# A change to a kernel

A Trainium2 kernel in Tile. Each change is traced through the code before it is run; then its result is given, and at the end why.

## The inputs

From the reference program:

~~~python
D_MODEL = 1024
BATCH = 1
SEQ = 1024
DEPTH = 2
CHUNK = 64
N_AB = (DEPTH + 1) // 2
N_C = DEPTH // 2
RMS_EPS = 1e-6
RG_WIDTH = D_MODEL
RG_BLOCKS = 16
RG_BLOCK = RG_WIDTH // RG_BLOCKS
RG_CONV = 4
RG_C = 8.0
HG_HEADS = 8
HG_DK = D_MODEL // HG_HEADS
HG_DV = D_MODEL // HG_HEADS
HG_KW = HG_HEADS * HG_DK
HG_VW = HG_HEADS * HG_DV
AB_SPLITS = (RG_WIDTH, RG_WIDTH, HG_KW, HG_KW, HG_VW, HG_VW)
AB_IN = sum(AB_SPLITS)
AB_OUT = RG_WIDTH + HG_VW
RW_HEAD = 64
RW_HEADS = D_MODEL // RW_HEAD
RW_WIDTH = RW_HEADS * RW_HEAD
RW_DECAY_LORA = 64
RW_AAA_LORA = 64
RW_GN_EPS = 64e-5
kernel_name = "hybrid_rglru_hgrn2_rwkv7_trunk"
_first_inputs = setup_inputs
_narrow_inputs = setup_inputs
~~~

The reference program's inputs, by name, type and shape:

~~~text
x: float32 [1, 1024, 1024]
pre_norm: float32 [2, 1024]
post_norm: float32 [2, 1024]
ab_w_in: float32 [1, 1024, 6144]
ab_w_out: float32 [1, 2048, 1024]
rg_conv_w: float32 [1, 4, 1024]
rg_conv_b: float32 [1, 1024]
rg_w_a: float32 [1, 16, 64, 64]
rg_b_a: float32 [1, 1024]
rg_w_x: float32 [1, 16, 64, 64]
rg_b_x: float32 [1, 1024]
rg_lambda: float32 [1, 1024]
hg_lower_bounds: float32 [3, 1024]
hg_out_norm: float32 [1, 128]
rw_mu: float32 [1, 6, 1024]
rw_w_in: float32 [1, 4, 1024, 1024]
rw_w_out: float32 [1, 1024, 1024]
rw_w0: float32 [1, 1024]
rw_w1: float32 [1, 1024, 64]
rw_w2: float32 [1, 64, 1024]
rw_a0: float32 [1, 1024]
rw_a1: float32 [1, 1024, 64]
rw_a2: float32 [1, 64, 1024]
rw_k_k: float32 [1, 1024]
rw_k_a: float32 [1, 1024]
rw_r_k: float32 [1, 16, 64]
rw_ln_w: float32 [1, 1024]
rw_ln_b: float32 [1, 1024]
~~~

## The kernel

This version passes the check below. Parts that the changes do not touch are left out, as marked.

~~~python
from contextlib import ExitStack
import concourse.bass as bass
import concourse.tile as tile
from concourse import mybir
from concourse.masks import make_identity
F32 = mybir.dt.float32
F32R = mybir.dt.float32r
U8 = mybir.dt.uint8
AF = mybir.ActivationFunctionType
ALU = mybir.AluOpType
AX = mybir.AxisListType
PSUM = bass.MemoryType.PSUM
DRAM = bass.MemoryType.DRAM
P = 128
S = 1024
D = 1024
KT = D // P
HALF = 512
EPS = 1e-6
GN_EPS = 64e-5
KAPPA = 0.6065306597126334
VECS = ["pre0", "pre1", "cw0", "cw1", "cw2", "cw3", "cb", "ba", "bx", "lam", "lb0", "lb1", "lb2",
        "mu0", "mu1", "mu2", "mu3", "mu4", "mu5", "w0", "a0", "kk", "ka", "rk"]
VIDX = {n: i * KT for i, n in enumerate(VECS)}
NV = len(VECS) * KT
class Steps:
    def __init__(self, gen, parts):
        self.gen, self.parts = gen, parts
    def __next__(self):
        return next(self.gen)
class Net:
    def __init__(self, tc, ctx, a, out):
        self.tc, self.nc, self.ctx, self.a, self.out = tc, tc.nc, ctx, a, out
        self.const = ctx.enter_context(tc.tile_pool(name="const", bufs=1))
        self.dram = ctx.enter_context(tc.tile_pool(name="dram", bufs=1, space=DRAM))
        self.psx = ExitStack()
        self.psd = self.psx.enter_context(self.pool("psd", 4, space=PSUM))
        self.pss = self.psx.enter_context(self.pool("pss", 4, space=PSUM))
        self.dps = lambda: self.psd.tile([P, HALF], F32, name="mm")
        self.consts()
        self.mgd = self.dram.tile([2 * KT, P, S], F32, name="mgd")
        self.x1d = self.dram.tile([S, D], F32, name="x1d")
# ... lines 43 to 47 left out
        self.u1ctx = ExitStack()
# ... lines 49 to 59 left out
    def pool(self, name, bufs, **kw):
        return self.tc.tile_pool(name=name, bufs=bufs, reuse_waits="tile", **kw)
    def consts(self):
        nc, c = self.nc, self.const
        self.ident = c.tile([P, P], F32, name="ident")
        make_identity(nc, self.ident)
        self.vec = c.tile([P, NV], F32, name="vec")
        nc.sync.dma_start(out=self.vec, in_=self.a["vec"])
        self.mhalf = c.tile([P, 64], F32, name="mhalf")
        nc.vector.memset(self.mhalf, -0.5)
        self.gnorm = c.tile([P, 1], F32, name="gnorm")
        nc.sync.dma_start(out=self.gnorm, in_=self.a["gnorm"])
    def v(self, name, e):
        i = VIDX[name] + e
        return self.vec[:, i:i + 1]
    def mask_from(self, pool, tmp, name, shape, conds):
# ... lines 76 to 79 left out
        m = tmp.tile([P, n], F32, name="mask_f")
# ... lines 81 to 87 left out
        u = pool.tile([P, n], U8, name=name)
        nc.vector.tensor_copy(u, m)
        return u
    def weights(self, cx, name, units, bufs):
        self.wp = cx.enter_context(self.pool(name, bufs))
        self.order, self.ahead = list(units), None
    def load_unit(self):
        nc, i = self.nc, self.order.pop(0)
        parts = []
        for h in range(2):
            w = self.wp.tile([P, 1024], F32, name="w", bufs=2)
            nc.gpsimd.dma_start(out=w, in_=self.a["W"][i, :, h * 1024:(h + 1) * 1024])
            hi = self.wp.tile([P, 1024], F32R, name="wh")
            nc.scalar.copy(hi, w)
            lo = self.wp.tile([P, 1024], F32R, name="wl")
            nc.gpsimd.tensor_sub(lo, w, hi.bitcast(F32))
            parts.append((hi, lo))
        return parts
    def unit(self):
        w = self.ahead or self.load_unit()
        self.ahead = self.load_unit() if self.order else None
        return w
    def split(self, x, hi, lo, eng=None):
        self.nc.scalar.copy(hi, x)
        (eng or self.nc.vector).tensor_sub(lo, x, hi.bitcast(F32))
    def dense_t2(self, w, e, uh, ul, th):
        nc = self.nc
        ps = self.psd.tile([P, HALF], F32, name="mm")
# ... lines 116 to 125 left out
    def dense_t(self, *args):
        g = self.dense_t2(*args)
        try:
            while True:
                next(g)
        except StopIteration as e:
            return e.value
    def dense_n(self, w, uh, ul, tt):
        nc = self.nc
        ps = self.dps()[:, 0:256]
        sl = slice(tt % 4 * P, (tt % 4 + 1) * P)
        for k in range(KT):
            a, b = uh[tt // 4][k][:, sl], ul[tt // 4][k][:, sl]
            c = slice(k % 4 * 256, (k % 4 + 1) * 256)
            h, l = w[k // 4][0][:, c], w[k // 4][1][:, c]
            nc.tensor.matmul(ps, lhsT=a, rhs=h, start=(k == 0), stop=False)
            nc.tensor.matmul(ps, lhsT=a, rhs=l, start=False, stop=False)
            nc.tensor.matmul(ps, lhsT=b, rhs=h, start=False, stop=(k == KT - 1))
        return ps
    def rstd(self, pool, ss, n, scale, eps):
        nc = self.nc
        r = pool.tile([P, n], F32, name="rstd")
        nc.gpsimd.tensor_scalar(r, ss, scale, eps, ALU.mult, ALU.add)
        nc.gpsimd.tensor_tensor(r, r, self.mhalf[:, 0:n], ALU.pow)
        return r
    def rstd2(self, pool, ss, n, scale, eps):
        nc = self.nc
        v, r, t = (pool.tile([P, n], F32, name=f"{k}{n}") for k in ("rv", "rr", "rt"))
        nc.vector.tensor_scalar(v, ss, scale, eps, ALU.mult, ALU.add)
        nc.scalar.activation(r, v, AF.Sqrt)
        nc.vector.reciprocal(r, r)
        nc.vector.tensor_mul(t, r, r)
        nc.vector.scalar_tensor_tensor(t, t, -0.5, v, ALU.mult, ALU.mult)
        nc.vector.scalar_tensor_tensor(r, t, 1.5, r, ALU.add, ALU.mult)
        return r
    def norm_rows(self, pool, x, sq):
        nc = self.nc
        ss = pool.tile([P, 1], F32, name="ss")
        nc.scalar.activation(sq, x, AF.Square, accum_out=ss)
        return self.rstd(pool, ss, 1, 1.0 / D, EPS)
    def layer0(self):
        tc, nc, a = self.tc, self.nc, self.a
        with ExitStack() as cx:
# ... lines 169 to 171 left out
            u3 = lambda n: [up.tile([P, KT, HALF], F32R, name=n) for _ in range(2)]
            uh3, ul3 = u3("uh"), u3("ul")
            uh, ul = ([[t[:, k, :] for k in range(KT)] for t in u] for u in (uh3, ul3))
            with ExitStack() as c2:
                xp = c2.enter_context(self.pool("xp", 3))
                gain = xp.tile([P, D], F32, name="gain", bufs=1)
                for tt in range(8):
                    x = xp.tile([P, D], F32, name="x")
# ... lines 180 to 182 left out
                    sq = xp.tile([P, D], F32, name="sq", bufs=2)
# ... lines 184 to 186 left out
                    for kh in range(2):
                        ps = self.pss.tile([P, 4, P], F32, name="sm")
# ... lines 189 to 197 left out
    def hgrn(self, cx, uh, ul):
# ... lines 199 to 203 left out
        lb = c.tile([P, KT], F32, name="lb")
        olb = c.tile([P, KT], F32, name="olb")
        e = [c.tile([P, KT], F32, name=f"lbe{i}") for i in range(3)]
        l = [self.vec[:, VIDX[f"lb{i}"]:VIDX[f"lb{i}"] + KT] for i in range(3)]
        mx = c.tile([P, KT], F32, name="lbm")
# ... lines 209 to 220 left out
        for b in (1, 2, 4, 8, 16):
# ... lines 222 to 224 left out
            lev[b] = c.tile([P, 256], U8, name=f"m_l{b}")
# ... lines 226 to 228 left out
        def dense():
            for j in range(4):
                VG = []
                for name in ("V", "G"):
                    w = self.unit()
                    VG.append([big.tile([P, 4, 256], F32, name=name) for _ in range(2)])
                    for tt in range(8):
# ... lines 236 to 239 left out
                        else:
                            sg = hp.tile([P, 256], F32, name="sg")
# ... lines 242 to 247 left out
                for th in range(2):
                    tr = []
                    for hd in range(2):
                        hh = 2 * j + hd
                        pq = yield from self.dense_t2(wq, hd, uh, ul, th)
                        sg = hp.tile([P, HALF], F32, name="sgq")
                        nc.scalar.activation(sg, pq, AF.Sigmoid)
                        Q = hp.tile([P, HALF], F32, name="Q", bufs=4)
                        nc.vector.tensor_mul(Q, pq, sg)
                        pf = yield from self.dense_t2(wf, hd, uh, ul, th)
                        F = hp.tile([P, HALF], F32, name="F", bufs=4)
                        nc.scalar.activation(F, pf, AF.Sigmoid)
                        nc.vector.tensor_scalar(F, F, olb[:, hh:hh + 1], lb[:, hh:hh + 1], ALU.mult, ALU.add)
                        K = hp.tile([P, HALF], F32, name="K", bufs=4)
# ... lines 262 to 266 left out
        for _ in dense():
# ... lines 268 to 272 left out
    def advance(gens):
        try:
            next(gens[0])
        except StopIteration:
            gens.pop(0)
    def hgrn_half(self, hp, stp, th, tr, st, diag, lev):
        nc = self.nc
        ST, tot = [], []
        for Q, F, K, V, G, row in tr:
            S_ = hp.tile([P, 4, P], F32, name="ST", bufs=4)
            nc.gpsimd.memset(S_, 0.0)
            ps = self.pss.tile([P, 4, P], F32, name="sm")
# ... lines 285 to 292 left out
        for b in (1, 2, 4, 8, 16, 32, 64):
            n = 64 // b
            for i, (Q, F, K, V, G, row) in enumerate(tr):
                Qv = Q.rearrange("p (c n two b) -> p c n two b", c=4, two=2, b=b)
                ps = self.pss.tile([P, 4, 64], F32, name="sm")
# ... lines 298 to 317 left out
            for i, (Q, F, K, V, G, row) in enumerate(tr):
                N = 4 * n
# ... lines 320 to 326 left out
                nt = hp.tile([P, N], F32, name=f"tot{b}")
# ... lines 328 to 330 left out
        for i, (Q, F, K, V, G, row) in enumerate(tr):
            ps = self.pss.tile([P, 4, P], F32, name="sm")
            for c in range(4):
                nc.tensor.transpose(ps[:, c, :], K[:, c * P:(c + 1) * P], self.ident)
            KN = hp.tile([P, 4, P], F32, name="KN")
            nc.scalar.copy(KN, ps)
            pz = self.pss.tile([P, 4, P], F32, name="sm")
            for c in range(4):
                nc.tensor.matmul(pz[:, c, :], lhsT=KN[:, c, :], rhs=V[:, c, :], start=True, stop=True)
            po = self.pss.tile([P, 4, P], F32, name="sm")
            s = st[i]
            for c in range(4):
# ... lines 343 to 345 left out
                ns = stp.tile([P, P], F32, name=f"st{i}")
# ... lines 347 to 353 left out
            sq = hp.tile([P, 4, P], F32, name="sqo")
            nc.scalar.activation(sq, po, AF.Square)
            ms = hp.tile([P, 4], F32, name="ms")
            nc.vector.tensor_reduce(ms, sq, AX.X, ALU.add)
            r = self.rstd(hp, ms, 4, 1.0 / P, EPS)
            OG = sq
# ... lines 360 to 362 left out
            ps = self.pss.tile([P, 4, P], F32, name="sm")
            for c in range(4):
                nc.tensor.transpose(ps[:, c, :], OG[:, c, :], self.ident)
            M = hp.tile([P, HALF], F32, name="sgq")
            nc.scalar.mul(M, ps.rearrange("p c t -> p (c t)"), self.gnorm)
            nc.sync.dma_start(out=self.mgd[row, :, th * HALF:(th + 1) * HALF], in_=M)
    def rglru(self, cx, uh, ul):
# ... lines 370 to 372 left out
        t = [sp.tile([P, KT], F32, name=f"sp{i}") for i in range(4)]
# ... lines 374 to 386 left out
        cneg = c.tile([P, KT], F32, name="cneg")
        cpos = c.tile([P, KT], F32, name="cpos")
# ... lines 389 to 392 left out
        for nm in ("rg_w_a", "rg_w_x"):
            w = sp.tile([P, KT, P], F32, name="bd_" + nm)
# ... lines 395 to 400 left out
        for j in range(4):
# ... lines 402 to 404 left out
            for e2 in range(2):
                e = 2 * j + e2
                XP = rp.tile([P, 4 + S], F32, name="XP", bufs=2)
                nc.gpsimd.memset(XP[:, 0:4], 0.0)
                for th in range(2):
                    ps = self.dense_t(wx, e2, uh, ul, th)
                    nc.scalar.copy(XP[:, 4 + th * HALF:4 + (th + 1) * HALF], ps)
                    xc = rp.tile([P, HALF], F32, name="xc")
# ... lines 413 to 419 left out
                    for i, bn in ((0, "ba"), (1, "bx")):
                        ps = self.pss.tile([P, HALF], F32, name="sm")
                        nc.tensor.matmul(ps, lhsT=bd[i][:, e, :], rhs=xc, start=True, stop=True)
                        gt = rp.tile([P, HALF], F32, name=f"gate{i}")
# ... lines 424 to 427 left out
            for e2 in range(2):
                for th in range(2):
                    ps = self.dense_t(wg, e2, uh, ul, th)
                    sg = rp.tile([P, HALF], F32, name="sgr")
# ... lines 432 to 435 left out
            for e, th, xc, gr, gi in inst:
                T = rp.tile([P, HALF], F32, name="T")
                nc.scalar.activation(T, gr, AF.Tanh, scale=cpos[:, e:e + 1])
                nc.scalar.activation(gr, gr, AF.Exp, scale=cneg[:, e:e + 1])
                a2 = rp.tile([P, HALF], F32, name="a2")
# ... lines 441 to 445 left out
            for (e, th, xc, gr, gi), T, sg in zip(inst, Ws, gs):
                nc.scalar.activation(T, T, AF.Sqrt)
                nc.vector.tensor_mul(xc, xc, T)
                H = rp.tile([P, HALF], F32, name="H", bufs=2)
# ... lines 450 to 454 left out
    def out0(self, cx):
        tc, nc, a = self.tc, self.nc, self.a
        up = self.u1pool
        self.ut = [up.tile([P, 1 + S], F32, name="ut") for _ in range(KT)]
# ... lines 459 to 462 left out
        mp = cx.enter_context(self.pool("mg", 16))
        rp = cx.enter_context(self.pool("rows", 1))
        self.mt = rp
        post = rp.tile([P, D], F32, name="post", bufs=1)
        nc.sync.dma_start(out=post, in_=a["rows"][0:1, :].broadcast_to([P, D]))
        for th in range(2):
            mh, ml = {}, {}
            for kg in order:
                for k4 in range(4):
                    k = kg * 4 + k4
                    m = mp.tile([P, HALF], F32, name="m", bufs=2)
                    nc.sync.dma_start(out=m, in_=self.mgd[k, :, th * HALF:(th + 1) * HALF])
                    mh[k] = mp.tile([P, HALF], F32R, name="mh")
                    ml[k] = mp.tile([P, HALF], F32R, name="ml")
                    self.split(m, mh[k], ml[k])
            Y = [rp.tile([P, D], F32, name="Y", bufs=4) for _ in range(4)]
            for dh in range(2):
                ps = [self.psd.tile([P, HALF], F32, name="mm") for _ in range(4)]
# ... lines 481 to 494 left out
            for t4 in range(4):
                tt = th * 4 + t4
                y = Y[t4]
                x = rp.tile([P, D], F32, name="xr")
                nc.sync.dma_start(out=x, in_=a["x"][tt * P:(tt + 1) * P, :])
                sq = rp.tile([P, D], F32, name="sq1")
# ... lines 501 to 506 left out
            for k in range(KT):
                ps = self.pss.tile([P, HALF], F32, name="sm")
# ... lines 509 to 514 left out
    def mix(self, p, k, th, out):
        nc = self.nc
        o = 1 + th * HALF
        u, sh = self.ut[k][:, o:o + HALF], self.ut[k][:, o - 1:o - 1 + HALF]
        nc.scalar.mul(out, u, self.omu[:, p * KT + k:p * KT + k + 1])
        nc.vector.scalar_tensor_tensor(out, sh, self.v(f"mu{p}", k), out, ALU.mult, ALU.add)
    def mix_parts(self, mp, p, th, eng=None):
        parts = [], []
        def steps():
            for k in range(KT):
                for x, n in zip(parts, "hl"):
                    x.append(mp.tile([P, HALF], F32R, name=f"x{n}{th}"))
                m = self.mt.tile([P, HALF], F32, name="mix", bufs=2)
                self.mix(p, k, th, m)
                self.split(m, parts[0][k], parts[1][k], eng)
                yield
        return Steps(steps(), parts)
    def mixes(self, mp, p, th, eng=None):
        hi = [mp.tile([P, HALF], F32R, name=f"xh{th}") for _ in range(KT)]
        lo = [mp.tile([P, HALF], F32R, name=f"xl{th}") for _ in range(KT)]
        for k in range(KT):
            m = self.mt.tile([P, HALF], F32, name="mix", bufs=2)
            self.mix(p, k, th, m)
            self.split(m, hi[k], lo[k], eng)
        return hi, lo
    def layer1_consts(self):
        nc, c = self.nc, self.const
        self.egc = c.tile([P, 16, KT], F32, name="egc")
        self.bon = c.tile([P, 8, 2, KT], F32, name="bon")
        self.omu = c.tile([P, 6 * KT], F32, name="omu")
# ... lines 545 to 547 left out
        self.hw0, self.ha0, self.hka, self.omka = (c.tile([P, KT], F32, name=n) for n in ("hw0", "ha0", "hka", "omka"))
# ... lines 549 to 552 left out
    def layer1_proj(self):
        tc, nc, a = self.tc, self.nc, self.a
        dt = lambda n, s: self.dram.tile(s, F32, name=n)
# ... lines 556 to 564 left out
        both = lambda x, y: ((x[0], y[0]), (x[1], y[1]))
        with ExitStack() as cx:
            self.weights(cx, "wp2", range(32, 48), 4)
            mp = cx.enter_context(self.pool("mx", KT))
            with ExitStack() as c2:
                lp = c2.enter_context(self.pool("lora", 1))
                l2 = lp.tile([P, D], F32, name="l2")
                nc.sync.dma_start(out=l2, in_=a["lora2"])
                LT = lp.tile([P, S], F32, name="LT")
                with ExitStack() as c3:
                    self.mt = c3.enter_context(self.pool("mt", 2))
                    l1 = self.mt.tile([P, KT, P], F32, name="l1", bufs=1)
                    nc.sync.dma_start(out=l1, in_=a["lora1"])
                    hi, lo = both(self.rmix, self.mixes(mp, 0, 1))
                    def receptance(w, j, th):
                        for e2 in range(2):
                            ps = self.dense_t(w, e2, hi, lo, th)
                            o = self.mt.tile([P, HALF], F32, name="r")
                            nc.scalar.copy(o, ps)
                            nc.sync.dma_start(out=self.rd[2 * j + e2, :, th * HALF:(th + 1) * HALF], in_=o)
# ... lines 585 to 589 left out
                    for th in range(2):
                        sl = slice(th * HALF, (th + 1) * HALF)
                        ps = [self.pss.tile([P, HALF], F32, name="sm") for _ in range(2)]
                        for k in range(KT):
                            for i in range(2):
                                r = slice(i * 64, (i + 1) * 64)
                                m = self.mt.tile([P, HALF], F32, name="mix")
# ... lines 597 to 608 left out
                with ExitStack() as c3:
                    kp = c3.enter_context(self.pool("kp", 2))
                    self.sel = kp.tile([P, 2], F32, name="sel", bufs=1)
                    nc.vector.memset(self.sel, 0.0)
                    nc.vector.memset(self.sel[0:64, 0:1], 1.0)
                    nc.vector.memset(self.sel[64:128, 1:2], 1.0)
                    rks = kp.tile([P, KT, 2], F32, name="rks", bufs=1)
# ... lines 616 to 619 left out
                    cst = kp.tile([P, 8, 64], F32, name="cst", bufs=1)
                    nc.gpsimd.memset(cst, 1.0)
                    nc.gpsimd.memset(cst[:, :, 0:1], 0.0)
                    self.rks, self.cst, self.LT, self.l2 = rks, cst, LT, l2
                    self.psd = c3.enter_context(self.pool("psd2", 3, space=PSUM))
                    self.pss = c3.enter_context(self.pool("pss2", 2, space=PSUM))
                    run = []
                    advance = lambda: [g for g in run if next(g, True) is None]
                    order = [(j, th) for j in range(2) for th in range(2)] + [(2, 0), (3, 0), (2, 1), (3, 1)]
                    w, self.mt, self.vgb = {}, kp, 2
                    v0, v1 = (self.mix_parts(mp, 2, th, nc.gpsimd) for th in range(2))
                    for j, th in order:
                        if j not in w:
                            w[j] = self.unit()
                        for e2 in range(2):
                            e = 2 * j + e2
                            pk = self.dense_t(w[j], e2, hi, lo, th)
                            R = kp.tile([P, HALF], F32, name="R", bufs=3)
                            nc.sync.dma_start(out=R, in_=self.rd[e, :, th * HALF:(th + 1) * HALF])
                            run.append(self.prep(kp, e, th, pk, R))
                            run = advance()
                            if j > 1 and th == 1:
                                next(v0), next(v0)
                    vh, vl = both(v0.parts, v1.parts)
                    vw = self.unit()
                    for tt in range(4):
                        run = advance()
                        self.vpiece(vw, vh, vl, 0, tt)
                        next(v1), next(v1)
            self.chain_phase(cx, mp, vh, vl, vw)
    def vpiece(self, w, hi, lo, j, tt):
        nc = self.nc
        ps = self.dense_n(w, hi, lo, tt)
        rs, cs = slice(tt * P, (tt + 1) * P), slice(j * 256, (j + 1) * 256)
        vo = self.mt.tile([P, 2, 256], F32, name="vg", bufs=self.vgb)
        o, vb = vo[:, 0], vo[:, 1]
        nc.scalar.copy(o, ps)
        for g in range(4):
            gs = slice(g * 64, (g + 1) * 64)
            nc.scalar.mul(vb[:, gs], ps[:, gs], self.bon[:, tt, j // 2, (j % 2) * 4 + g:(j % 2) * 4 + g + 1])
        nc.sync.dma_start(out=self.vd[rs, :, cs], in_=vo)
    def gpiece(self, w, hi, lo, j, tt):
        nc = self.nc
        ps = self.dense_n(w, hi, lo, tt)
        rs, cs = slice(tt * P, (tt + 1) * P), slice(j * 256, (j + 1) * 256)
        o = self.mt.tile([P, 2, 256], F32, name="vg", bufs=self.vgb)[:, 0]
        nc.scalar.activation(o, ps, AF.Sigmoid)
        nc.vector.tensor_mul(o, ps, o)
        nc.sync.dma_start(out=self.gd[rs, cs], in_=o)
    def chain_phase(self, cx, mp, hi, lo, w):
        nc, a = self.nc, self.a
        both = lambda x, y: ((x[0], y[0]), (x[1], y[1]))
        self.mp = mp
        self.psb = cx.enter_context(self.pool("psb", 1, space=PSUM))
        self.nd = 0
        def dps():
            self.nd += 1
            return self.bank("pd" if self.nd % 2 else "pe")
        self.dps = dps
        self.big = big = cx.enter_context(self.pool("cb", 1))
        self.cc = [cx.enter_context(self.pool("cc0", 1))]
        self.mt, self.vgb = cx.enter_context(self.pool("mt2", 2)), 3
        ivx = ExitStack()
        self.iv = ivx.enter_context(self.pool("iv", 2))
        self.invert_consts()
        self.merges = []
        self.solves = [self.solve_pairs(i) for i in (0, 2, 4, 6)]
        self.SV, self.YTc, self.G, self.Y, self.yd = {}, {}, {}, {}, self.dram.tile([16, P, HALF], F32, name="yd")
        for j in range(4):
            w = self.unit() if j else w
            for tt in range(0 if j else 4, 8):
                self.vpiece(w, hi, lo, j, tt)
                self.background(5)
                if j == 3 and tt == 4:
                    g0 = self.mixes(mp, 3, 0, nc.gpsimd)
        g1 = self.mixes(mp, 3, 1, nc.gpsimd)
        self.u1ctx.close()
        self.cc.append(cx.enter_context(self.pool("cc1", 1, side="right")))
        hi, lo = both(g0, g1)
        self.chain_consts()
        self.values(0)
        nc.gpsimd.memset(self.SV[0][0:64, 0], 0.0)
        nc.gpsimd.memset(self.SV[0][64:128, 1], 0.0)
        for _ in self.gram(0):
            pass
        self.dps = lambda: self.bank("po")
        def gates():
            for j in range(4):
                w = self.unit()
                for tt in range(8):
                    self.gpiece(w, hi, lo, j, tt)
                    yield
        def output():
            for tt in range(8):
                yield from self.project(tt)
        self.fill = gates()
        for ch in range(16):
            if ch == 8:
                while self.solves or self.merges:
                    self.background(8)
                ivx.close()
                self.gp = cx.enter_context(self.pool("gp", 2))
                self.output_consts()
                self.W = {}
            if ch == 9:
                self.turn(0)
                self.turn(1)
                self.fill = output()
            if ch + 1 < 16:
                self.values(ch + 1)
                gr = self.gram(ch + 1)
            else:
                gr = iter(())
            for i, _ in enumerate(self.chain(ch)):
                self.background(6)
                next(gr, None)
                if ch > 0:
                    next(self.fill, None)
                if ch == 8 and i < 2:
                    self.norm(i)
                if ch == 8 or ch == 9 and i < 2:
                    self.output_weight(ch - 8, i) if ch == 8 else (self.output_weight(1, 2 * i), self.output_weight(1, 2 * i + 1))
            for _ in gr:
                pass
        self.norm(15)
        self.turn(15)
        for _ in self.fill:
            pass
    def background(self, n):
        for _ in range(n):
            if not self.solves:
                break
            if next(self.solves[0], True) is not None:
                self.solves.pop(0)
        for g in self.merges[:2]:
            if next(g, True) is not None:
                self.merges.remove(g)
    def solve_pairs(self, i):
        for _ in zip(self.invert(i), self.invert(i + 1)):
            yield
        self.merges += [self.merge(ch) for ch in range(2 * i, 2 * i + 4)]
    def output_weight(self, dh, i):
        nc = self.nc
        w = self.wp.tile([P, 1024], F32, name="w", bufs=2)
        nc.gpsimd.dma_start(out=w, in_=self.a["W"][48 + i // 2 * 2 + dh, :, i % 2 * 1024:(i % 2 + 1) * 1024])
        for q in range(2):
            hi = self.mp.tile([P, HALF], F32R, name=f"xh{dh}")
            lo = self.mp.tile([P, HALF], F32R, name=f"xl{dh}")
            self.split(w[:, q * HALF:(q + 1) * HALF], hi, lo, nc.gpsimd)
            self.W[2 * i + q, dh] = hi, lo
    def prep(self, kp, e, th, pk, R):
        nc = self.nc
# ... lines 772 to 775 left out
        t = lambda n, **kw: kp.tile([P, HALF], F32, name=n, **kw)
        c3 = lambda x: x.rearrange("p (c t) -> p c t", t=64)
        pw = self.pss.tile([P, HALF], F32, name="l")
        nc.tensor.matmul(pw, lhsT=l2[0:64, es], rhs=LT[0:64, sl], start=True, stop=True)
        pa = self.pss.tile([P, HALF], F32, name="l")
        nc.tensor.matmul(pa, lhsT=l2[64:128, es], rhs=LT[64:128, sl], start=True, stop=True)
        KK, SQ = t("KK"), t("SQ")
        nc.scalar.activation(SQ, pk, AF.Square, scale=self.v("kk", e))
        SG, IC = t("SG"), t("IC", bufs=3)
# ... lines 785 to 787 left out
        pn = self.pss.tile([P, 4, 2], F32, name="n", bufs=1)
        for q in range(4):
            nc.tensor.matmul(pn[:, q, :], lhsT=SQ[:, q * P:(q + 1) * P], rhs=self.sel, start=True, stop=True)
        KP = t("KP")
        nc.scalar.activation(KP, IC, AF.Identity, scale=self.hka[:, e:e + 1], bias=self.omka[:, e:e + 1])
        GC = t("GC", bufs=3)
# ... lines 794 to 796 left out
        rn = kp.tile([P, 4, 2], F32, name="rn")
        nc.vector.tensor_scalar(rn, pn, 1e-24, None, ALU.max)
        nc.vector.reciprocal(rn, rn)
        E1 = kp.tile([P, 8, 65], F32, name="E1")
# ... lines 801 to 805 left out
        pr = self.pss.tile([P, HALF], F32, name="n", bufs=1)
        for q in range(4):
            for h in range(2):
                nc.tensor.matmul(pr[64 * h:64 * h + 64, q * P:(q + 1) * P],
                                 lhsT=rn[:, q, h:h + 1].broadcast_to([P, 64]), rhs=self.ident, start=True, stop=True)
        nc.vector.scalar_tensor_tensor(IC, IC, 1.0, KK, ALU.add, ALU.mult)
        BT = IC
        nc.vector.scalar_tensor_tensor(BT, IC, 0.5, E2, ALU.mult, ALU.mult)
        AR = kp.tile([P, 8, P], F32, name="AR", bufs=2)
        nc.vector.tensor_mul(AR[:, :, 64:128], c3(R), E1[:, :, 1:65])
        RK = R
# ... lines 817 to 823 left out
        ps = self.pss.tile([P, 8, 64], F32, name="s")
# ... lines 825 to 828 left out
        pb = self.pss.tile([P, 4, 2], F32, name="s")
        for q in range(4):
            nc.tensor.matmul(pb[:, q, :], lhsT=RK[:, q * P:(q + 1) * P], rhs=rks[:, e, :], start=True, stop=True)
        nc.vector.tensor_copy(self.bon[:, th * 4:(th + 1) * 4, :, e], pb)
        AB = kp.tile([P, 8, 64], F32, name="AB")
        nc.scalar.copy(AB, ps)
        nc.sync.dma_start(out=self.ard[cs, :, e, :].rearrange("c p t -> p c t"), in_=AR)
        for x, o in ((BT, (0, 64)), (KTt, (64, 0))):
# ... lines 837 to 846 left out
    def invert_consts(self):
        nc, iv = self.nc, self.iv
        self.YT = [iv.tile([P, KT, 64], F32, name=f"YT{i}", bufs=1) for i in range(2)]
        for t in self.YT:
            nc.gpsimd.memset(t, 0.0)
        self.YI = iv.tile([P, 8, 48], F32, name="YI", bufs=1)
        nc.gpsimd.memset(self.YI, 0.0)
        for d in range(2):
            for r in range(8):
                nc.gpsimd.memset(self.YI[64 * d:64 * d + 64, r, 8 * d + r:48:32], 1.0)
    def invert(self, cp):
        nc, iv = self.nc, self.iv
        BL = iv.tile([P, 1024], F32, name="BL")
        for d in range(2):
# ... lines 861 to 863 left out
        YP = iv.tile([P, 8, 48], F32, name="YP")
        nc.gpsimd.tensor_copy(YP, self.YI)
        PR = iv.tile([P, 512], F32, name="PR")
        def fv(t, off, dims):
            return bass.AP(t.tensor, t.offset + off, [list(t.ap[0])] + dims)
        yield
        def solve(yo, nk, ao):
            for i in range(1, 16):
                n = i + 1
                kd = [[16, nk]] if nk > 1 else []
                k0 = [[0, nk]] if nk > 1 else []
                pr = fv(PR, 0, ([[8 * n, nk]] if nk > 1 else []) + [[n, 8], [1, n]])
                nc.vector.tensor_mul(pr, fv(YP, yo, kd + [[48, 8], [1, n]]),
                                     fv(BL, ao + i, k0 + [[0, 8], [32, n]]))
                yield
                nc.vector.tensor_reduce(fv(YP, yo + i, kd + [[48, 8]]), pr, AX.X, ALU.add)
                yield
        yield from solve(0, 1, 0)
        for q in range(4):
# ... lines 883 to 885 left out
            yield
            nc.vector.tensor_reduce(YP[:, 2 * q:2 * q + 2, 16:32], pr, AX.X, ALU.add)
            yield
        yield from solve(16, 2, 528)
# ... lines 890 to 892 left out
    def merge(self, ch):
        nc, iv, cp = self.nc, self.iv, ch // 2
        YT = self.YT[ch % 2]
        for i in range(2):
            for h in range(2):
                m = ch % 2 * 32 + i * 16 + h * 8
                xv = self.xb[cp, m:m + 8].rearrange("e r t -> r e t")
                o = 64 * h + 32 * i
                nc.sync.dma_start(out=YT[o:o + 16, :, 32 * i:32 * i + 32], in_=xv[:, :, 0:32])
                nc.sync.dma_start(out=YT[o + 16:o + 32, :, 32 * i + 16:32 * i + 32], in_=xv[:, :, 32:48])
        A12 = iv.tile([P, KT, 32], F32, name="A12", bufs=2)
        for h in range(2):
            nc.sync.dma_start(out=A12[64 * h:64 * h + 32], in_=self.a12d[ch, h])
        for _ in range(3):
            yield
        X1 = iv.tile([P, KT, 32], F32, name="X1", bufs=2)
        F = A12
        nc.vector.transpose(X1.rearrange("p e t -> p (e t)"), YT[:, :, 0:32])
        yield
        ps = self.bank("pi").rearrange("p (e t) -> p e t", t=64)
        for e in range(KT):
            for h in range(2):
                r, r2 = slice(64 * h, 64 * h + 32), slice(64 * h + 32, 64 * h + 64)
                nc.tensor.matmul(ps[r2, e, 0:32], lhsT=A12[r, e, :], rhs=X1[r, e, :], start=True, stop=True)
        for h in range(2):
            r2 = slice(64 * h + 32, 64 * h + 64)
            nc.scalar.copy(F[r2], ps[r2, :, 0:32])
        yield
        ps = self.bank("pi").rearrange("p (e t) -> p e t", t=64)
        for e in range(KT):
            for h in range(2):
                r, r2 = slice(64 * h, 64 * h + 32), slice(64 * h + 32, 64 * h + 64)
                nc.tensor.matmul(ps[r, e, 0:32], lhsT=F[r2, e, :], rhs=YT[r2, e, 32:64], start=True, stop=True)
        for h in range(2):
            r = slice(64 * h, 64 * h + 32)
            nc.scalar.copy(YT[r, :, 32:64], ps[r, :, 0:32])
        nc.sync.dma_start(out=self.ytd[ch], in_=YT.rearrange("p e t -> p (e t)"))
    def chain_consts(self):
        nc, big = self.nc, self.big
        gm = big.tile([P, P], F32, name="gm")
        for lo_, base in ((0, 0), (64, 64)):
            m = big.tile([P, P], F32, name="mask_g")
            mv = m.rearrange("p (a b) -> p a b", b=64)
            nc.gpsimd.memset(m, 1.0)
            nc.gpsimd.affine_select(out=mv, in_=mv, pattern=[[1, 2], [1, 64]], compare_op=ALU.is_ge, fill=0.0,
                                    base=base - 1, channel_multiplier=-1)
            nc.vector.tensor_copy(gm[lo_:lo_ + 64, :], m[lo_:lo_ + 64, :])
        self.gm = gm
    def output_consts(self):
        nc, a = self.nc, self.a
        rows = []
        for i in range(2):
            r = self.gp.tile([P, HALF], F32, name=f"ln{i}", bufs=1)
            for h in range(2):
                nc.sync.dma_start(out=r[64 * h:64 * h + 64], in_=a["ln"][i, h:h + 1, :].broadcast_to([64, HALF]))
            rows.append(r)
        self.lnw, self.lnb = rows
        self.post = self.gp.tile([P, D], F32, name="post1", bufs=1)
        nc.sync.dma_start(out=self.post, in_=a["rows"][1:2, :].broadcast_to([P, D]))
    BANKS = {"pg": ("g", 2), "pt": ("t", 1), "pq": ("t", 1), "pi": ("t", 1), "pc": ("c", 2), "py": ("y", 1),
             "po": ("o", 2), "pd": ("o", 2), "pe": ("g", 2)}
    def bank(self, name):
        tag, n = self.BANKS[name]
        return self.psb.tile([P, HALF], F32, name=name, tag=tag, bufs=n)
    def values(self, ch):
        nc = self.nc
        SV = self.SV[ch] = self.cc[ch % 2].tile([P, 2, KT, 64], F32, name="SV")
        for h in range(2):
            o = 64 - 64 * h
            nc.sync.dma_start(out=SV[o:o + 64, h].rearrange("p e v -> p (e v)"),
                              in_=self.vd[ch * 64:(ch + 1) * 64, 0, h * HALF:(h + 1) * HALF])
        YT = self.YTc[ch] = self.cc[ch % 2].tile([P, KT, 64], F32, name="YTc")
        nc.sync.dma_start(out=YT.rearrange("p e t -> p (e t)"), in_=self.ytd[ch])
    def gram(self, ch):
        nc = self.nc
        GM = self.cc[ch % 2].tile([P, 2, KT, P], F32, name="GM")
        for h in range(2):
            hs = slice(64 * h, 64 * h + 64)
            nc.sync.dma_start(out=GM[hs, h], in_=self.ard[ch, hs])
        BK = self.big.tile([P, KT, P], F32, name="BK")
        nc.sync.dma_start(out=BK, in_=self.bkd[ch])
        RB = self.cc[ch % 2].tile([P, KT, 64], F32, name="RB")
        bc = lambda x, n: x.rearrange("p (o t) -> p o t", o=1).broadcast_to([n, 4, x.shape[-1]])
        yield
        for eg in range(2):
            ps = [self.bank("pg").rearrange("p (q t) -> p q t", t=P) for _ in range(2)]
            for q in range(4):
                for h in range(2):
                    hs = slice(64 * h, 64 * h + 64)
                    nc.tensor.matmul(ps[h][:, q, :], lhsT=BK[hs, eg * 4 + q, :], rhs=GM[hs, h, eg * 4 + q, :],
                                     start=True, stop=True)
            for h in range(2):
                es = slice(eg * 4, eg * 4 + 4)
                b, k = slice(64 * h, 64 * h + 64), slice(64 - 64 * h, 128 - 64 * h)
                nc.vector.tensor_mul(GM[k, h, es, :], ps[h][k], bc(self.gm[k, :], 64))
                nc.vector.tensor_mul(RB[b, es, :], ps[h][b, :, 64:128], bc(self.gm[b, 64:128], 64))
            yield
        BS = self.big.tile([P, KT, P], F32, name="BS")
        eg_ = self.egc[:, ch, :].rearrange("p (e o) -> p e o", o=1).broadcast_to([P, KT, P])
        nc.gpsimd.tensor_mul(BS, BK, eg_)
        NK = self.cc[ch % 2].tile([P, KT, P], F32, name="NK")
        for eg in range(2):
            ps = self.bank("pt").rearrange("p (q t) -> p q t", t=P)
            for q in range(4):
                nc.tensor.transpose(ps[:, q, :], BS[:, eg * 4 + q, :], self.ident)
            nc.scalar.copy(NK[:, eg * 4:eg * 4 + 4, :], ps)
        self.G[ch] = GM, RB, NK
    def chain(self, ch):
        nc = self.nc
        GM, RB, NK = self.G.pop(ch)
        SV, YT = self.SV.pop(ch), self.YTc.pop(ch)
        H = [slice(0, 64), slice(64, 128)]
        eh = [(e, h) for e in range(KT) for h in range(2)]
        pv = lambda ps: ps.rearrange("p (e v) -> p e v", v=64)
        ps = pv(self.bank("pc"))
        for e, h in eh:
            nc.tensor.matmul(ps[H[h], e, :], lhsT=GM[:, h, e, 0:64], rhs=SV[:, h, e, :], start=True, stop=True)
        B = self.cc[ch % 2].tile([P, KT, 64], F32, name="B")
        nc.scalar.copy(B, ps)
        py = pv(self.bank("py"))
        for e, h in eh:
            nc.tensor.matmul(py[H[h], e, :], lhsT=GM[:, h, e, 64:128], rhs=SV[:, h, e, :], start=(e == 0), stop=False,
                             skip_group_check=True)
        if ch < 15:
            se = self.cc[ch % 2].tile([P, KT, 64], F32, name="se")
            for h in range(2):
                eg = self.egc[H[h], ch, :].rearrange("p (e o) -> p e o", o=1).broadcast_to([64, KT, 64])
                nc.gpsimd.tensor_mul(se[H[h]], SV[H[h], h], eg)
        yield
        ps = pv(self.bank("pc"))
        for e, h in eh:
            nc.tensor.matmul(ps[H[h], e, :], lhsT=YT[H[h], e, :], rhs=B[H[h], e, :], start=True, stop=True)
        for h in range(2):
            (nc.scalar.copy if h else nc.vector.tensor_copy)(SV[H[h], h], ps[H[h]])
        yield
        if ch < 15:
            ps = pv(self.bank("pc"))
            for e, h in eh:
                nc.tensor.matmul(ps[H[h], e, :], lhsT=NK[:, e, H[h]], rhs=SV[:, h, e, :], start=True, stop=True)
            for h in range(2):
                nc.vector.tensor_add(self.SV[ch + 1][H[h], h], ps[H[h]], se[H[h]])
        yield
        for e, h in eh:
            nc.tensor.matmul(py[H[h], e, :], lhsT=RB[H[h], e, :], rhs=SV[H[h], h, e, :], start=False, stop=(e == KT - 1),
                             skip_group_check=True)
        y = self.cc[ch % 2].tile([P, HALF], F32, name="B")
        nc.scalar.copy(y, py.rearrange("p e v -> p (e v)"))
        nc.sync.dma_start(out=self.yd[ch], in_=y)
        yield
    def norm(self, ch):
        nc, gp = self.nc, self.gp
        g3 = lambda x: x.rearrange("p (g v) -> p g v", v=64)
        bc = lambda x: x.rearrange("p (g o) -> p g o", o=1).broadcast_to([P, KT, 64])
        y = gp.tile([P, HALF], F32, name="yn")
        nc.sync.dma_start(out=y, in_=self.yd[ch])
        V = gp.tile([P, HALF], F32, name="V1")
        G = gp.tile([P, HALF], F32, name="G1")
        for h in range(2):
            hs = slice(64 * h, 64 * h + 64)
            src = (slice(ch * 64, (ch + 1) * 64), slice(h * HALF, (h + 1) * HALF))
            nc.sync.dma_start(out=V[hs], in_=self.vd[src[0], 1, src[1]])
            nc.sync.dma_start(out=G[hs], in_=self.gd[src])
        nc.gpsimd.tensor_add(V, V, self.lnb)
        nc.gpsimd.tensor_mul(V, V, G)
        nc.gpsimd.tensor_mul(G, G, self.lnw)
        m = gp.tile([P, KT], F32, name="m8")
        nc.vector.tensor_reduce(m, g3(y), AX.X, ALU.add)
        nc.vector.tensor_scalar(m, m, 1.0 / 64, None, ALU.mult)
        nc.vector.tensor_sub(g3(y), g3(y), bc(m))
        sq = gp.tile([P, HALF], F32, name="sq2", bufs=1)
        nc.scalar.activation(sq, y, AF.Square)
        va = gp.tile([P, KT], F32, name="va")
        nc.vector.tensor_reduce(va, g3(sq), AX.X, ALU.add)
        r = self.rstd2(gp, va, KT, 1.0 / 64, GN_EPS)
        nc.gpsimd.tensor_mul(g3(G), g3(G), bc(r))
        nc.vector.tensor_mul(y, y, G)
        nc.vector.tensor_add(y, y, V)
        self.Y[ch] = y
    def turn(self, ch):
        nc, y, p = self.nc, self.Y.pop(ch), ch % 2
        if p == 0:
            self.yh = self.wp.tile([P, KT, P], F32R, name="yh", tag="wh")
            self.yl = self.wp.tile([P, KT, P], F32R, name="yl", tag="wl")
        ps = self.bank("pq")
        for q in range(4):
            nc.tensor.transpose(ps[:, q * P:(q + 1) * P], y[:, q * P:(q + 1) * P], self.ident)
        T = slice(64 * p, 64 * p + 64)
        self.split(ps.rearrange("p (k t) -> p k t", t=64), self.yh[:, :, T], self.yl[:, :, T])
    def project(self, tt):
        nc, gp = self.nc, self.gp
        sl = slice(tt * P, (tt + 1) * P)
        yh, yl = self.yh, self.yl
        ss = gp.tile([P, 2], F32, name="ss2")
        o = self.wp.tile([P, D], F32, name="o", tag="wh")
        x1 = self.wp.tile([P, D], F32, name="x1", tag="wl")
        nc.sync.dma_start(out=x1, in_=self.x1d[sl, :])
        for dh in range(2):
            ds = slice(dh * HALF, (dh + 1) * HALF)
            po = self.bank("po")
            for k in range(KT):
                h, l = self.W[k, dh]
                nc.tensor.matmul(po, lhsT=yh[:, k, :], rhs=h, start=(k == 0), stop=False)
                nc.tensor.matmul(po, lhsT=yh[:, k, :], rhs=l, start=False, stop=False)
                nc.tensor.matmul(po, lhsT=yl[:, k, :], rhs=h, start=False, stop=(k == KT - 1))
                if k == 3:
                    if tt < 7 and (tt, dh) != (6, 1):
                        self.norm(2 * tt + 2 + dh)
                    yield
            nc.scalar.copy(o[:, ds], po)
            sq = gp.tile([P, HALF], F32, name="sq2", bufs=1)
            nc.scalar.activation(sq, o[:, ds], AF.Square, accum_out=ss[:, dh:dh + 1])
            if dh == 0:
                yield
        s1 = gp.tile([P, 1], F32, name="s1")
        nc.vector.tensor_add(s1, ss[:, 0:1], ss[:, 1:2])
        r = self.rstd2(gp, s1, 1, 1.0 / D, EPS)
        nc.vector.scalar_tensor_tensor(o, o, r, self.post, ALU.mult, ALU.mult)
        nc.vector.tensor_add(x1, x1, o)
        nc.sync.dma_start(out=self.out[sl, :], in_=x1)
        if tt < 7:
            self.turn(2 * tt + 2)
            if tt < 6:
                self.turn(2 * tt + 3)
        yield
def pack(inputs):
# ... lines 1118 to 1122 left out
    vg = rw[2:].reshape(2, D, KT, 2, 64).transpose(0, 1, 3, 2, 4).reshape(2, D, D)
# ... lines 1124 to 1127 left out
    W = np.concatenate([w_in, w_out0, rw, w_out1], axis=0)
# ... lines 1129 to 1145 left out
def kernel(**inputs):
# ... lines 1147 to 1151 left out
    for name, arr in packed.items():
        arrays["in_" + name] = arr
        aps[name] = nc.dram_tensor("in_" + name, arr.shape, mybir.dt.from_np(arr.dtype), kind="ExternalInput").ap()
    out = nc.dram_tensor("out_0", (S, D), F32, kind="ExternalOutput").ap()
# ... lines 1156 to 1161 left out
~~~

## The check

Each version is built for the chip and then run in the instruction-level simulator with its race detector on. The run must end, and the outputs must be finite and agree with the reference within bounds. A version can fail by a data race, a semaphore race, a deadlock, NaN or inf, wrong values, a read of memory that it has not written, or a refusal by the build. The simulator fills memory that was never written with NaN and refuses most reads of bytes that still belong to an earlier tile. Tile gives a tile its slot at its first write; tiles of one tag take their slots in the order in which the code first writes them, while other ready work may be reordered; a deadlock over slots is found when the kernel is built.

## Change 1, to the kernel above

~~~diff
--- before.py
+++ after.py
@@ -641,12 +641,24 @@
                             if j > 1 and th == 1:
                                 next(v0), next(v0)
                     vh, vl = both(v0.parts, v1.parts)
-                    vw = self.unit()
-                    for tt in range(4):
+                    vg = self.pieces(self.vpiece, vh, vl)
+                    for i in range(6):
                         run = advance()
-                        self.vpiece(vw, vh, vl, 0, tt)
-                        next(v1), next(v1)
-            self.chain_phase(cx, mp, vh, vl, vw)
+                        next(vg)
+                        next(v1, None)
+                        if i < 4:
+                            next(v1, None)
+            self.chain_phase(cx, mp, vg, 32 - 6)
+    def pieces(self, piece, hi, lo):
+        for a in (0, 2):
+            w = {}
+            for th in range(2):
+                for j in (a, a + 1):
+                    if th == 0:
+                        w[j] = self.unit()
+                    for tt in range(4 * th, 4 * th + 4):
+                        piece(w[j], hi, lo, j, tt)
+                        yield
     def vpiece(self, w, hi, lo, j, tt):
         nc = self.nc
         ps = self.dense_n(w, hi, lo, tt)
@@ -666,7 +678,7 @@
         nc.scalar.activation(o, ps, AF.Sigmoid)
         nc.vector.tensor_mul(o, ps, o)
         nc.sync.dma_start(out=self.gd[rs, cs], in_=o)
-    def chain_phase(self, cx, mp, hi, lo, w):
+    def chain_phase(self, cx, mp, vg, n):
         nc, a = self.nc, self.a
         both = lambda x, y: ((x[0], y[0]), (x[1], y[1]))
         self.mp = mp
@@ -679,23 +691,19 @@
         self.big = big = cx.enter_context(self.pool("cb", 1))
         self.cc = [cx.enter_context(self.pool("cc0", 1))]
         self.mt, self.vgb = cx.enter_context(self.pool("mt2", 2)), 3
+        self.im = cx.enter_context(self.pool("im", 2))
         ivx = ExitStack()
         self.iv = ivx.enter_context(self.pool("iv", 2))
         self.invert_consts()
-        self.merges = []
+        self.merges, self.done = [], set()
         self.solves = [self.solve_pairs(i) for i in (0, 2, 4, 6)]
         self.SV, self.YTc, self.G, self.Y, self.yd = {}, {}, {}, {}, self.dram.tile([16, P, HALF], F32, name="yd")
-        for j in range(4):
-            w = self.unit() if j else w
-            for tt in range(0 if j else 4, 8):
-                self.vpiece(w, hi, lo, j, tt)
-                self.background(5)
-                if j == 3 and tt == 4:
-                    g0 = self.mixes(mp, 3, 0, nc.gpsimd)
-        g1 = self.mixes(mp, 3, 1, nc.gpsimd)
-        self.u1ctx.close()
-        self.cc.append(cx.enter_context(self.pool("cc1", 1, side="right")))
-        hi, lo = both(g0, g1)
+        g0, g1 = (self.mix_parts(mp, 3, th, nc.gpsimd) for th in range(2))
+        for i in range(n):
+            next(vg)
+            self.background(4)
+            if i >= n - 8:
+                next(g0)
         self.chain_consts()
         self.values(0)
         nc.gpsimd.memset(self.SV[0][0:64, 0], 0.0)
@@ -703,19 +711,14 @@
         for _ in self.gram(0):
             pass
         self.dps = lambda: self.bank("po")
-        def gates():
-            for j in range(4):
-                w = self.unit()
-                for tt in range(8):
-                    self.gpiece(w, hi, lo, j, tt)
-                    yield
         def output():
             for tt in range(8):
                 yield from self.project(tt)
-        self.fill = gates()
+        self.fill = self.pieces(self.gpiece, *both(g0.parts, g1.parts))
         for ch in range(16):
+            gr = iter(())
             if ch == 8:
-                while self.solves or self.merges:
+                while self.solves:
                     self.background(8)
                 ivx.close()
                 self.gp = cx.enter_context(self.pool("gp", 2))
@@ -724,21 +727,31 @@
             if ch == 9:
                 self.turn(0)
                 self.turn(1)
+                for _ in self.fill:
+                    pass
                 self.fill = output()
-            if ch + 1 < 16:
+            if 0 < ch < 15:
                 self.values(ch + 1)
                 gr = self.gram(ch + 1)
-            else:
-                gr = iter(())
             for i, _ in enumerate(self.chain(ch)):
-                self.background(6)
+                self.background(7)
+                if ch == 0 and i < 2:
+                    for _ in range(4):
+                        next(g1)
+                if ch == 0 and i == 1:
+                    self.u1ctx.close()
+                    self.cc.append(cx.enter_context(self.pool("cc1", 1, side="right")))
+                    self.values(1)
+                    gr = self.gram(1)
                 next(gr, None)
-                if ch > 0:
-                    next(self.fill, None)
+                next(self.fill, None)
                 if ch == 8 and i < 2:
                     self.norm(i)
-                if ch == 8 or ch == 9 and i < 2:
-                    self.output_weight(ch - 8, i) if ch == 8 else (self.output_weight(1, 2 * i), self.output_weight(1, 2 * i + 1))
+                if ch == 8:
+                    self.output_weight(0, i)
+                if ch == 9 and i < 2:
+                    self.output_weight(1, 2 * i)
+                    self.output_weight(1, 2 * i + 1)
             for _ in gr:
                 pass
         self.norm(15)
@@ -846,7 +859,7 @@
                               in_=AB[64 * h:64 * h + 32, :, 32:64])
     def invert_consts(self):
         nc, iv = self.nc, self.iv
-        self.YT = [iv.tile([P, KT, 64], F32, name=f"YT{i}", bufs=1) for i in range(2)]
+        self.YT = [self.im.tile([P, KT, 64], F32, name=f"YT{i}", bufs=1) for i in range(2)]
         for t in self.YT:
             nc.gpsimd.memset(t, 0.0)
         self.YI = iv.tile([P, 8, 48], F32, name="YI", bufs=1)
@@ -900,12 +913,12 @@
                 o = 64 * h + 32 * i
                 nc.sync.dma_start(out=YT[o:o + 16, :, 32 * i:32 * i + 32], in_=xv[:, :, 0:32])
                 nc.sync.dma_start(out=YT[o + 16:o + 32, :, 32 * i + 16:32 * i + 32], in_=xv[:, :, 32:48])
-        A12 = iv.tile([P, KT, 32], F32, name="A12", bufs=2)
+        A12 = self.im.tile([P, KT, 32], F32, name="A12", bufs=2)
         for h in range(2):
             nc.sync.dma_start(out=A12[64 * h:64 * h + 32], in_=self.a12d[ch, h])
         for _ in range(3):
             yield
-        X1 = iv.tile([P, KT, 32], F32, name="X1", bufs=2)
+        X1 = self.im.tile([P, KT, 32], F32, name="X1", bufs=2)
         F = A12
         nc.vector.transpose(X1.rearrange("p e t -> p (e t)"), YT[:, :, 0:32])
         yield
@@ -927,6 +940,7 @@
             r = slice(64 * h, 64 * h + 32)
             nc.scalar.copy(YT[r, :, 32:64], ps[r, :, 0:32])
         nc.sync.dma_start(out=self.ytd[ch], in_=YT.rearrange("p e t -> p (e t)"))
+        self.done.add(ch)
     def chain_consts(self):
         nc, big = self.nc, self.big
         gm = big.tile([P, P], F32, name="gm")
@@ -961,6 +975,8 @@
             o = 64 - 64 * h
             nc.sync.dma_start(out=SV[o:o + 64, h].rearrange("p e v -> p (e v)"),
                               in_=self.vd[ch * 64:(ch + 1) * 64, 0, h * HALF:(h + 1) * HALF])
+        while ch not in self.done:
+            self.background(8)
         YT = self.YTc[ch] = self.cc[ch % 2].tile([P, KT, 64], F32, name="YTc")
         nc.sync.dma_start(out=YT.rearrange("p e t -> p (e t)"), in_=self.ytd[ch])
     def gram(self, ch):
~~~

### Trace

1. Hunks in order.
- `layer1_proj`: four calls of `vpiece` become six `next(vg)`; `v1` is stepped with a default.
- New `pieces`: two weight units are held at once, order a, th, j, tt. It touches tags `w`, `wh`, `wl`.
- `chain_phase`: takes `vg` and 26. New pool `im` below `iv`, new set `done`. `mixes` is replaced by `mix_parts` for g0/g1. `u1ctx.close()`, `cc1`, `values(1)` and `gram(1)` move into chain(0) at i == 1.
- Gates run from ch 0. At ch 8 only solves are drained. `background(7)`.
- `YT`, `A12`, `X1` move to `im`; `merge` ends with `self.done.add(ch)`; `values` loops until its chunk is in `done`.

2. Piece counts. `pieces` yields 2 x 2 x 2 x 4 = 32. The first six are j=0 tt 0..3, then j=1 tt 0,1; `32 - 6` = 26 remain, so `next(vg)` without a default never runs out. th=0 occupies pieces 0..7 and 16..23; th=1 occupies 8..15 and 24..31.

3. Are the mixed inputs there? v0 gets two nexts for each of four (j>1, th==1) trips: 8 steps. v1 gets 8 steps in i = 0..3, and the two further calls return None. Piece 8, the first with th=1, comes after all of them. `Steps` has `__next__`, so `next(v1, None)` works.

4. Does `vpiece` at j=1 read `bon` too early? It reads `self.bon[:, tt, 0, 4+g]`, so e = 4..7, th 0. The preps for (2,0) and (3,0) are appended at least four e2 trips before the last. The yields of `prep` are partly left out. In the passing code, though, the last prep gets one advance on its own trip and four more, and then no code advances it again, yet its `bon` and DRAM results are needed. By piece 4, prep (e=7, th=0) has had 1 + 4 + 5 = 10 advances. The write precedes the read in trace order. The last prep now gets seven advances, which is no fewer than before.

5. Weight slots: `wh` and `wl` have 4 slots, two per unit. At piece 4, `w[1] = self.unit()` also traces the ahead load of unit 38 (the third value unit, counting 36 as first). Its first write to `wh` needs w[0]'s slots, and w[0] is read again by pieces 8..11, traced later. Is that a cycle? Pieces 8..11 need w[0], v1's parts, a bank `pd`/`pe`, a `vg` slot and `bon`; none depends on unit 38. The blocked copy is therefore only not ready, and the later matmuls may be scheduled ahead of it. Unit 39 is traced at piece 16, after the last reads of w[1] (12..15), and is consumed only afterwards. Unit 40, traced at piece 20, waits for w[2] at 24..27; again those pieces do not need it. The `w` staging tag with two slots is written only by loads in the same order. The gates repeat the pattern: unit 42 waits for pieces 8..11. No circular wait is found.

6. g0 overwrites v0's slots `xh0`/`xl0`, 8 each. It is stepped for i = 18..25, after pieces 24..31. The last reads of v0 are piece 23 at i = 17. Eight steps finish g0. g1 writes `xh1` in chain(0) at i = 0 and i = 1, four steps each, after all 32 value pieces. `self.u1ctx.close()` follows g1's eighth step, so no later read of `ut` exists.

7. Gates read lists filled lazily. `both(g0.parts, g1.parts)` holds list references. Pieces 0..7 use g0, which is full; piece 8 comes in ch 2, after g1. Four per chunk gives 32 after ch 7; ch 8 draws None. So `gd` is complete before `norm(0)` in ch 8, and `yh` in `turn(0)` takes slots from finished units. `output_weight(0, i)` in ch 8 overwrites `xh0` after its last gate read; `xh1` follows in ch 9, and project(0) needs dh=1 only at i = 2, when all eight are made.

8. `self.SV[ch + 1]` in chain(0). It is used after the second yield. The loop body at i == 1 appends `cc1` and calls `values(1)`, so `SV[1]` exists when the generator resumes. `gram(1)` has three yields; it is drawn at i = 1, 2, 3 and the tail loop drains it, setting `G[1]` before chain(1). Before that, only `self.cc[0]` is indexed. For ch 1..14 the branch `0 < ch < 15` supplies both; ch 15 needs none.
SV bytes: the DMA fills rows 64:128 of h=0 and 0:64 of h=1; `tensor_add` fills the state halves. For chunk 0 the memsets do.

9. Is `ytd[ch]` written before `values` reads it? `done.add(ch)` follows the DMA into `self.ytd[ch]`, and the read is traced after the while loop. Termination: each `background(8)` advances a solve or, with none left, the merges. The solver appends ch 2i..2i+3, so every chunk up to 15 eventually enters `done`.

10. Could merges ch and ch+2 share `YT[ch % 2]` while interleaved? `self.merges[:2]` steps a pair; both start in the same call with equal yield counts and finish in the same call. Additions come in fours, so pairs stay aligned. Each `pi` bank is written and copied between yields, so no bank of tag `t` is held across another allocation.

11. `ivx.close()` with merges pending at ch 8. After creation, a merge touches `YT`, `A12`, `X1`, all in `im`, plus DRAM and PSUM; its local `iv` is no longer used for a tile. BL, YP, PR, YI belong to finished solves. `iv` was opened after `im`, so it is still the top of its side, and `gp` follows it.

12. Space at ch 8. `im` = 4096 + 2048 + 2048 = 8192 bytes and stays beside `gp`. `gp` = ln 4096, post1 4096, yn/V1/G1 12288, sq2 2048 = 22528, plus ten small names with two slots, 2560 even at 128 bytes each. `cc1` = 4096 + 2048 + 8192 + 2048 + 4096 + 2048 + 2048 = 24576. Sum 57856. The earlier moment holds `im` and `iv`: 8192 + 8192 + 3072 + 4096 + 1536 = 25088 from printed tiles, plus eight `ut` of 4100, 32800: sum 57888. The passing code already had that second total over the same lower pools, so the new peak is covered, assuming pools keep their space for their lifetime. The printed code shows no other pool growing.

13. Engines and banks. `mix_parts` with `nc.gpsimd` subtracts SBUF from SBUF, legal since the Trainium skill's PSUM page only bars GpSimd from PSUM. Gates in ch 0 use `po`, tag `o`, and no other live user is interleaved there. Banks still total 2+1+2+1+2 = 8.

14. Weighing. No certain fault was found. The riskiest new access is the ahead load that must wait for w[0]'s th=1 reads; pieces 8..11 do not depend on it, which closes it. Second is the merge running past `ivx.close()`, closed by `self.im.tile`. The left-out part of `prep` and tight space keep some doubt. The forecast is a pass.

Verdict before the run: it passes the check (chance of passing: 82 in 100).

### Result

The version passed the check.

## Why change 1 passed

A near version produced NaN or inf:

~~~text
NonfiniteError: ytd_8339 has 65536 nan elements, 100%
~~~

From that version to this one (the hunks that bear on the fault; 6 others are left out):

~~~diff
--- before.py
+++ after.py
@@ -682,21 +692,17 @@
         self.cc = [cx.enter_context(self.pool("cc0", 1))]
         self.mt, self.vgb = cx.enter_context(self.pool("mt2", 2)), 3
+        self.im = cx.enter_context(self.pool("im", 2))
         ivx = ExitStack()
         self.iv = ivx.enter_context(self.pool("iv", 2))
         self.invert_consts()
-        self.merges = []
+        self.merges, self.done = [], set()
         self.solves = [self.solve_pairs(i) for i in (0, 2, 4, 6)]
         self.SV, self.YTc, self.G, self.Y, self.yd = {}, {}, {}, {}, self.dram.tile([16, P, HALF], F32, name="yd")
-        for j in range(4):
-            u = w[j] if j < 2 else self.unit()
-            for tt in range(4 if j < 2 else 0, 8):
-                self.vpiece(u, hi, lo, j, tt)
-                self.background(4)
-                if j == 3 and tt == 4:
-                    g0 = self.mixes(mp, 3, 0, nc.gpsimd)
-        g1 = self.mixes(mp, 3, 1, nc.gpsimd)
-        self.u1ctx.close()
-        self.cc.append(cx.enter_context(self.pool("cc1", 1, side="right")))
-        hi, lo = both(g0, g1)
+        g0, g1 = (self.mix_parts(mp, 3, th, nc.gpsimd) for th in range(2))
+        for i in range(n):
+            next(vg)
+            self.background(4)
+            if i >= n - 8:
+                next(g0)
         self.chain_consts()
         self.values(0)
@@ -727,19 +728,29 @@
                 self.turn(0)
                 self.turn(1)
+                for _ in self.fill:
+                    pass
                 self.fill = output()
-            if ch + 1 < 16:
+            if 0 < ch < 15:
                 self.values(ch + 1)
                 gr = self.gram(ch + 1)
-            else:
-                gr = iter(())
             for i, _ in enumerate(self.chain(ch)):
-                self.background(6)
+                self.background(7)
+                if ch == 0 and i < 2:
+                    for _ in range(4):
+                        next(g1)
+                if ch == 0 and i == 1:
+                    self.u1ctx.close()
+                    self.cc.append(cx.enter_context(self.pool("cc1", 1, side="right")))
+                    self.values(1)
+                    gr = self.gram(1)
                 next(gr, None)
-                if ch > 0:
-                    next(self.fill, None)
+                next(self.fill, None)
                 if ch == 8 and i < 2:
                     self.norm(i)
-                if ch == 8 or ch == 9 and i < 2:
-                    self.output_weight(ch - 8, i) if ch == 8 else (self.output_weight(1, 2 * i), self.output_weight(1, 2 * i + 1))
+                if ch == 8:
+                    self.output_weight(0, i)
+                if ch == 9 and i < 2:
+                    self.output_weight(1, 2 * i)
+                    self.output_weight(1, 2 * i + 1)
             for _ in gr:
                 pass
@@ -930,4 +941,5 @@
             nc.scalar.copy(YT[r, :, 32:64], ps[r, :, 0:32])
         nc.sync.dma_start(out=self.ytd[ch], in_=YT.rearrange("p e t -> p (e t)"))
+        self.done.add(ch)
     def chain_consts(self):
         nc, big = self.nc, self.big
@@ -964,4 +976,6 @@
             nc.sync.dma_start(out=SV[o:o + 64, h].rearrange("p e v -> p (e v)"),
                               in_=self.vd[ch * 64:(ch + 1) * 64, 0, h * HALF:(h + 1) * HALF])
+        while ch not in self.done:
+            self.background(8)
         YT = self.YTc[ch] = self.cc[ch % 2].tile([P, KT, 64], F32, name="YTc")
         nc.sync.dma_start(out=YT.rearrange("p e t -> p (e t)"), in_=self.ytd[ch])
~~~

The easiest place to break was `values(ch)` being traced before `merge(ch)` had traced its DMA into `self.ytd[ch]`. The guard is `while ch not in self.done: self.background(8)`, with `self.done.add(ch)` after that DMA.

The near version has neither line. Its message reports 65536 NaN, 100%, in `ytd`: 128 x 512, one whole chunk. It does not name the chunk. A read placed ahead of its write in the code has no earlier writer to wait for.

On the printed yields, a solve pair ends on its 70th step and each merge takes six calls. The near version makes 24 calls of `background(4)`, so chunks 0 and 1 merge in calls 18 to 23, and 2 and 3 in calls 24 to 29. `values(2)` comes after 28 calls, one short. `values(4)` comes after 36, while merge 4 ends in call 37. Chunk 2 is the likely first; lines of `invert` are left out.

The older kernel was protected by pace: 28 calls of `background(5)`. Here the 26 calls and `background(7)` also clear both counts, 30 against 29 and 38 against 37. The loop makes the order independent of such margins. Dropping the loop alone was not run. The rule that unwritten memory is NaN comes from the stated check.

On a chip. No chip run of this version is shown, and a pass in the simulator leaves that open.

The trace in hindsight. Step 9 decided it, naming the read and the loop that orders it, though it never counted how narrow the pace alone is.

Step 5 is false in "unit 38 (the third value unit, counting 36 as first)": `range(32, 48)` less four gate and four value units puts the values at 40 to 43, so the third is 42. Its "Unit 39" is 43, "Unit 40" is 44 and the gates' "unit 42" is 46; the slot argument stands.

Step 9 is false in "or, with none left, the merges": every `background` call steps `self.merges[:2]`, also while solves remain.

Steps 4 and 12 leaned on left-out lines or assumed pool lifetimes. The pass settles the build's space and slot doubts, and `bon`.

To carry over. When a producer generator is paced by a count and a consumer reads its DRAM result by chunk, count calls up to each read, or find a guard such as `while ch not in self.done` set after the write.
